# A change to a kernel

A Trainium2 kernel in Tile. Each change is traced through the code before it is run; then its result is given, and at the end why.

## The inputs

From the reference program:

~~~python
D_MODEL = 2048
BATCH = 1
SEQ = 256
DEPTH = 1
MEM_LEN = 256
D_MIX = 2 * D_MODEL
GM_WIDTH = D_MODEL // 2 * 2 // 2 * 2 // 2
GM_WIDTH = D_MIX // 2
GM_GROUPS = 4
GM_CHUNK = 128
SSM_WIDTH = D_MIX - GM_WIDTH
SSM_HEADDIM = 64
SSM_HEADS = SSM_WIDTH // SSM_HEADDIM
SSM_GROUPS = 8
SSM_STATE = 128
SSM_CONV = 4
SSM_CHUNK = 128
SSM_CONV_CH = SSM_WIDTH + 2 * SSM_GROUPS * SSM_STATE
IN_COLS = 2 * GM_WIDTH + SSM_WIDTH + SSM_CONV_CH + SSM_HEADS
XA_HEADS = 4
XA_HEADDIM = D_MODEL // XA_HEADS
D_FF = 5632
EPS = 1e-6
kernel_name = "hybrid_gmlp_ssd_macaron_memxattn"
_drawn_inputs = setup_inputs
def setup_inputs(seed: int = 0) -> dict:
    key = jax.random.key(seed)
    ks = jax.random.split(key, 32)
    f32 = jnp.float32
    def nrm(k, shape, scale):
        return jax.random.normal(k, shape, f32) * scale
    def gain(k, shape):
        return 1.0 + 0.1 * jax.random.normal(k, shape, f32)
    L = DEPTH
    dt0 = jnp.exp(jax.random.uniform(ks[12], (L, SSM_HEADS), f32) * (np.log(0.1) - np.log(0.001)) + np.log(0.001))
    dt_bias = dt0 + jnp.log(-jnp.expm1(-dt0))
    return {
        "x": nrm(ks[0], (BATCH, SEQ, D_MODEL), 1.0),
        "mem": nrm(ks[1], (BATCH, MEM_LEN, D_MODEL), 1.0),
        "ffn1_norm": gain(ks[2], (L, D_MODEL)),
        "ffn1_w_gu": nrm(ks[3], (L, D_MODEL, 2 * D_FF), D_MODEL ** -0.5),
        "ffn1_w_down": nrm(ks[4], (L, D_FF, D_MODEL), D_FF ** -0.5),
        "mix_norm": gain(ks[5], (L, D_MODEL)),
        "w_in": nrm(ks[6], (L, D_MODEL, IN_COLS), D_MODEL ** -0.5),
        "gm_v_norm": gain(ks[7], (L, GM_WIDTH)),
        "gm_w_s": nrm(ks[8], (L, GM_GROUPS, GM_CHUNK, GM_CHUNK), GM_CHUNK ** -0.5),
        "gm_b_s": gain(ks[9], (L, GM_GROUPS, GM_CHUNK)),
        "ssm_conv_w": nrm(ks[10], (L, SSM_CONV, SSM_CONV_CH), SSM_CONV ** -0.5),
        "ssm_conv_b": nrm(ks[11], (L, SSM_CONV_CH), 0.02),
        "ssm_dt_bias": dt_bias,
        "ssm_a_log": jnp.log(jax.random.uniform(ks[13], (L, SSM_HEADS), f32, 1.0, 16.0)),
        "ssm_d": gain(ks[14], (L, SSM_HEADS)),
        "ssm_norm": gain(ks[15], (L, SSM_WIDTH)),
        "w_out": nrm(ks[16], (L, D_MIX, D_MODEL), D_MIX ** -0.5),
        "xa_norm": gain(ks[17], (L, D_MODEL)),
        "mem_norm": gain(ks[18], (L, D_MODEL)),
        "xa_w_q": nrm(ks[19], (L, D_MODEL, D_MODEL), D_MODEL ** -0.5),
        "xa_w_kv": nrm(ks[20], (L, D_MODEL, 2 * D_MODEL), D_MODEL ** -0.5),
        "xa_w_o": nrm(ks[21], (L, D_MODEL, D_MODEL), D_MODEL ** -0.5),
        "ffn2_norm": gain(ks[22], (L, D_MODEL)),
        "ffn2_w_gu": nrm(ks[23], (L, D_MODEL, 2 * D_FF), D_MODEL ** -0.5),
        "ffn2_w_down": nrm(ks[24], (L, D_FF, D_MODEL), D_FF ** -0.5),
        "final_norm": gain(ks[25], (D_MODEL,)),
    }
def setup_inputs(seed=0):
    import zlib
    import numpy as np
    out = dict(_drawn_inputs(seed))
    spreads = {}
    factors = {'ssm_conv_b': 3.972, 'xa_norm': 7.312, 'mem_norm': 5.096, 'ffn2_norm': 6.719}
    for name, (base, spread) in spreads.items():
        noise = np.random.default_rng([zlib.crc32(name.encode()), seed]).standard_normal(out[name].shape)
        drawn = base * np.exp(spread * noise) if base else spread * noise
        out[name] = __import__('jax').numpy.asarray(drawn.astype(out[name].dtype))
    for name, factor in factors.items():
        out[name] = (out[name] * factor).astype(out[name].dtype)
    return out
~~~

## The kernel

This version passes the check below. Parts that the changes do not touch are left out, as marked.

~~~python
from contextlib import ExitStack
import concourse.bass as bass
import concourse.tile as tile
from concourse import mybir
from concourse.masks import make_identity
from concourse._compat import with_exitstack
F32 = mybir.dt.float32
F32R = mybir.dt.float32r
AF = mybir.ActivationFunctionType
ALU = mybir.AluOpType
AX = mybir.AxisListType
PSUM = bass.MemoryType.PSUM
DRAM = bass.MemoryType.DRAM
P = 128
D = 2048
S = 256
NT = S // P
DFF = 5632
GM = 2048
SSM = 2048
HEADS = 32
HD = 64
GROUPS = 8
REP = HEADS // GROUPS
CONV = 4
XH = 4
XD = D // XH
EPS = 1e-6
BIG = 3.0e38
NC = 512
KG = 4
KP = 2
LOG1P_TERMS = 9
C_FFN1, C_MIX, C_SSM, C_XA, C_MEM, C_FFN2 = (16 * i for i in range(6))
C_CW = 96
C_CB = C_CW + 128
C_GB = C_CB + 32
N_COLS = C_GB + 4
@with_exitstack
def hybrid_layer(ctx: ExitStack, tc: tile.TileContext, x, mem, w_gu1, w_dn1, w_in, w_s, w_out,
                 w_q, w_kv, w_o, w_gu2, w_dn2, cols, rows, gm_vn, fin, out):
    nc = tc.nc
    const = ctx.enter_context(tc.tile_pool(name="const", bufs=1))
    wraw = ctx.enter_context(tc.tile_pool(name="wraw", bufs=3))
    whigh = ctx.enter_context(tc.tile_pool(name="whigh", bufs=3))
    wlow = ctx.enter_context(tc.tile_pool(name="wlow", bufs=2))
    wsum = ctx.enter_context(tc.tile_pool(name="wsum", bufs=1))
    wshigh = ctx.enter_context(tc.tile_pool(name="wshigh", bufs=1))
    wslow = ctx.enter_context(tc.tile_pool(name="wslow", bufs=1))
    big = ctx.enter_context(tc.tile_pool(name="big", bufs=12))
    tmp = ctx.enter_context(tc.tile_pool(name="tmp", bufs=6))
    small = ctx.enter_context(tc.tile_pool(name="small", bufs=2))
    mm = ctx.enter_context(tc.tile_pool(name="mm", bufs=8, space=PSUM))
    dram = ctx.enter_context(tc.tile_pool(name="dram", bufs=1, space=DRAM))
    steps, put_off = [0], []
    def pe(ins):
        return tc.keep_in_program_order(ins)
    def matmul(out, lhsT, rhs, start=False, stop=False):
        return pe(nc.tensor.matmul(out, lhsT=lhsT, rhs=rhs, start=start, stop=stop))
    def transpose(out, in_, identity):
        return pe(nc.tensor.transpose(out=out, in_=in_, identity=identity))
    def later(fn, by=1):
        put_off.append((steps[0] + by, len(put_off), fn))
    def step(shut=False, of=1):
        steps[0] += of
        for job in sorted(put_off, key=lambda j: j[:2]):
            if job[0] <= steps[0] and not shut:
                put_off.remove(job)
                job[2]()
    def slot(shape, dtype, name):
        return big.tile(shape, dtype, name=name, tag="slot")
    def half_k(dtype, name):
        return tmp.tile([P, NC], dtype, name=name, tag="t2k")
    def side(name):
        return mm.tile([P, NC], F32, name=name, tag="bank")
    h = [const.tile([P, NT, NC], F32, name=f"h{n}") for n in range(4)]
    x_v = x.rearrange("(t p) d -> p t d", p=P)
    def x_load(i, queue=nc.sync):
        c = i * KP * P
        queue.dma_start(out=h[c // NC][:, :, c % NC:c % NC + KP * P], in_=x_v[:, :, c:c + KP * P])
    x_load(0, nc.scalar)
    col = const.tile([P, N_COLS], F32, name="col")
    nc.scalar.dma_start(out=col, in_=cols)
    x_load(2, nc.scalar)
    warm = const.tile([P, 1], F32, name="warm")
    nc.vector.memset(warm, 0.0)
    nc.scalar.activation(warm, warm, AF.Silu)
    rowb = const.tile([P, 3, HEADS], F32, name="rowb")
    nc.gpsimd.dma_start(out=rowb, in_=rows.rearrange("(o r) h -> o r h", o=1).broadcast_to([P, 3, HEADS]))
    ident = const.tile([P, P], F32, name="ident")
    make_identity(nc, ident)
    ones = const.tile([P, P], F32, name="ones")
    nc.gpsimd.memset(ones, 1.0)
    neghalf = const.tile([P, NT], F32, name="neghalf")
    nc.gpsimd.memset(neghalf, -0.5)
    pair = const.tile([2 * HEADS, HEADS], F32, name="pair")
    nc.gpsimd.tensor_tensor(out=pair, in0=ident[:2 * HEADS, :HEADS], in1=ident[:2 * HEADS, HEADS:2 * HEADS], op=ALU.add)
    PLAIN = {(0, 0): 0, (0, 1): 1, (1, 0): 2, (1, 1): 3}
    FOR_SUMS = {(0, 0): 0, (1, 0): 1, (1, 1): 2, (0, 1): 3}
    def load(w, r0, cs, at, fine=False):
        raw = wraw.tile([P, 2 * KP, NC], F32, name="raw")
# ... lines 102 to 118 left out
        return raw
    def behind(instructions):
        order = ExitStack()
        for ins in instructions:
            order.enter_context(tc.issue_after(ins))
        return order
    def high(pool, x, n):
        t = pool.tile([P, 2 * KP, NC], F32R, name="hi")
        nc.scalar.copy(out=t[:, :n], in_=x[:, :n])
        return t
    last_split = []
    def split_op(**kw):
        with behind(last_split):
            last_split[:] = [nc.vector.tensor_tensor(**kw).ins]
    def low(pool, x, hi, n):
        t = pool.tile([P, 2 * KP, NC], F32R, name="lo")
        split_op(out=t[:, :n], in0=x[:, :n], in1=hi[:, :n].bitcast(F32), op=ALU.subtract)
        return t
    def split(raw, fine=False):
        if not fine:
            hi = high(whigh, raw, 2 * KP)
            return hi, low(wlow, raw, hi, 2 * KP)
        hi = whigh.tile([P, 2 * KP, NC], F32R, name="hi")
        lo = wlow.tile([P, 2 * KP, NC], F32R, name="lo")
        for b in range(2 * KP):
            nc.scalar.copy(out=hi[:, b], in_=raw[:, b])
            split_op(out=lo[:, b], in0=raw[:, b], in1=hi[:, b].bitcast(F32), op=ALU.subtract)
        return hi, lo
    def split_sums(raw):
        t = wsum.tile([P, 4, NC], F32, name="sum")
        split_op(out=t[:, 0:2], in0=raw[:, 0:3:2], in1=raw[:, 3:4].broadcast_to([P, 2, NC]), op=ALU.add)
        split_op(out=t[:, 2], in0=t[:, 0], in1=raw[:, 2], op=ALU.add)
        split_op(out=t[:, 3], in0=t[:, 2], in1=raw[:, 1], op=ALU.add)
        hi = high(whigh, raw, 3)
        lo = low(wlow, raw, hi, 3)
        thi = high(wshigh, t, 4)
        tlo = low(wslow, t, thi, 4)
        return [(hi[:, i], lo[:, i]) for i in range(3)] + [(thi[:, i], tlo[:, i]) for i in range(4)]
    ready = {}
    def proj_tok(w, r0, xts, cs, evac, kts=D // P):
        n = kts // KP
        ps = {}
        for i in range(n):
            hi, lo = split(load(w, r0 + i * KP * P, cs, PLAIN))
            order = [(t, k) for k in range(KP) for t in range(NT)]
            if i in (0, n - 1):
                order.sort()
            for t, k in order:
                if t not in ps:
                    ps[t] = [side("acc") for _ in range(2)]
                kt = i * KP + k
                xh, xl = tokens(xts[i], k, t)
                first, last = kt == 0, kt == n * KP - 1
                for j in range(2):
                    matmul(ps[t][j], xh, hi[:, 2 * k + j], start=first)
                    matmul(ps[t][j], xh, lo[:, 2 * k + j])
                for j in range(2):
                    matmul(ps[t][j], xl, hi[:, 2 * k + j], stop=last)
                if last:
                    evac(t, ps[t])
            step()
    SOWN = {"m2": (2, 1), "m3": (7, 2), "m4": (3, 6)}
    SHARED = {"m1": (0, 0), "m6": (6, 5), "m5": (5, 3), "m7": (4, 4)}
    HOME = {(0, 0): "m2", (0, 1): "m3", (1, 0): "m4", (1, 1): "c11"}
    def tokens(x, k, t=None):
        f, n = (0, NT) if t is None else (t, 1)
        if len(x.shape) == 4:
            return tuple(x[:, i, 2 * k + f:2 * k + f + n].rearrange("p f s -> p (f s)") for i in range(2))
        return tuple(x[:, k, i * S + f * P:i * S + (f + n) * P] for i in range(2))
    def proj_sum(w, r0, xps, kinds, cs, mid, evac, order=None, fine=0):
        n = len(kinds)
        order = list(range(n)) if order is None else order
        s_at = [m for m, i in enumerate(order) if kinds[i] == "S"]
        c_at = [m for m, i in enumerate(order) if kinds[i] == "C"]
        banks = {}
        def product(name, pairs, stop):
            start = name not in banks
            if start:
                banks[name] = side("acc")
            seq = [x for ah, al, bh, bl in pairs for x in ((ah, bh), (ah, bl), (al, bh))]
            for m, (a, b) in enumerate(seq):
                matmul(banks[name], a, b, start=start and m == 0, stop=stop and m == len(seq) - 1)
        for m, i in enumerate(order):
            end = m == n - 1
            key = (id(w), r0, i, cs)
# ... lines 204 to 217 left out
            else:
                x = xps[i]
                with behind(xps.made[i] if m < fine else ()):
                    hi, lo = split(raw, m < fine)
                turns = [((t, j), range(KP)) for t, j in HOME]
                if m < fine:
                    turns = [((t, j), (k,)) for k in range(KP) for j in range(2) for t in range(NT)]
                for a, ((t, j), ks) in enumerate(turns):
                    name = HOME[t, j]
                    product(name, [(*tokens(x, k, t), hi[:, 2 * k + j], lo[:, 2 * k + j]) for k in ks],
                            m == (c_at[-1] if name == "c11" else n - 1))
                    if end and ks[-1] == KP - 1:
                        evac(t, j, banks[name])
                    if a == len(turns) // 2 - 1:
                        step(shut=s_at[0] <= m < s_at[-1], of=0.5)
                step(shut=s_at[0] - 1 < m < s_at[-1], of=0.5)
                continue
            step(shut=s_at[0] - 1 < m < s_at[-1])
    def proj_feat(w, xts, n0):
        ps = [side("acc").rearrange("p (c s) -> p c s", c=2) for _ in range(2)]
        for i in range(D // P // (2 * KP)):
            raw = wraw.tile([P, 2 * KP, NC], F32, name="raw")
            nc.sync.dma_start(out=raw, in_=w[2 * i * KP * P:2 * (i + 1) * KP * P, n0:n0 + NC].rearrange(
                "(k p) n -> p k n", p=P))
            hi, lo = split(raw)
            for k in range(2 * KP):
                kt = 2 * i * KP + k
# ... lines 245 to 250 left out
                for c in range(4):
                    cs = slice(c * P, (c + 1) * P)
                    o = ps[c // 2][:, c % 2, :]
                    matmul(o, hi[:, k, cs], xh, start=first and c % 2 == 0)
                    matmul(o, hi[:, k, cs], xl)
                    matmul(o, lo[:, k, cs], xh, stop=last and c % 2 == 1)
            step()
        return ps
    def sum_sq(ss, src):
        junk = half_k(F32, "junk")
        return nc.scalar.activation(junk, src, AF.Square, accum_out=ss)
    def rstd_of(ss, name, r=None):
        n = ss.shape[1]
        r = small.tile([P, n], F32, name=f"rstd_{name}", bufs=1) if r is None else r
        ms = small.tile([P, n], F32, name="ms")
        nc.vector.tensor_reduce(out=ms, in_=ss, axis=AX.X, op=ALU.add)
        nc.vector.tensor_scalar(out=ms, in0=ms, scalar1=1.0 / D, scalar2=EPS, op0=ALU.mult, op1=ALU.add)
        nc.gpsimd.tensor_tensor(out=r, in0=ms, in1=neghalf[:, :n], op=ALU.pow)
        return r
    def to_operand(srcs, dst, q, c0=None, of=None):
        of = q if of is None else of
        ps = side("tpose").rearrange("p (k s) -> p k s", k=2)
        for k in range(2):
            for t in range(NT):
                transpose(out=ps[:, k, t * P:(t + 1) * P],
                          in_=srcs[t][:, (of + k) * P:(of + k + 1) * P], identity=ident)
        if c0 is None:
            hi = nc.scalar.copy(out=dst[:, q:q + 2, :S], in_=ps)
            lo = nc.vector.tensor_tensor(out=dst[:, q:q + 2, S:], in0=ps,
                                         in1=dst[:, q:q + 2, :S].bitcast(F32), op=ALU.subtract)
        else:
            scs = [col[:, c0 + of + k:c0 + of + k + 1] for k in range(2)]
            for k in range(2):
                hi = nc.scalar.activation(dst[:, q + k, :S], ps[:, k, :], AF.Copy, scale=scs[k])
            for k in range(2):
                lo = nc.vector.scalar_tensor_tensor(out=dst[:, q + k, S:], in0=ps[:, k, :], scalar=scs[k],
                                                    in1=dst[:, q + k, :S].bitcast(F32),
                                                    op0=ALU.mult, op1=ALU.subtract)
        return hi.ins, lo.ins
    def operand_later(srcs, to, name, c0=None, by=1):
        def half(q):
            if q == 0:
                to.append(slot([P, KG, 2 * S], F32R, name))
            return to_operand(srcs, to[at], q, c0)
        at = len(to) + sum(1 for o in owed if o is to)
        owed.append(to)
        def first():
            owed.remove(to)
            assert len(to) == at
            half(0)
            later(lambda: half(2), by=0)
        later(first, by)
    owed = []
    class Pieces(dict):
        def __init__(self, kinds, name, donor=None):
            self.kinds, self.name, self.half, self.made, self.donor = kinds, name, None, {}, donor
        def add(self, srcs, q, c0):
            return self.put(len(self), srcs, q, c0)
        def home(self, at):
            kind, donor = self.kinds[at], self.donor
            if self.half is None and donor is not None and len(donor) == len(donor.kinds):
                self.half, donor.half = donor.half, None
            if kind == "S":
                dst = slot([P, 2, 8, P], F32R, self.name + "s")
            elif self.half is None:
                two = slot([P, 2, KP, 2 * S], F32R, self.name)
                dst, self.half = two[:, 0], two[:, 1]
            else:
                dst, self.half = self.half, None
            self[at] = dst
            return dst
        def put(self, at, srcs, q, c0):
            dst = self.home(at)
            if self.kinds[at] == "C":
                self.made[at] = to_operand(srcs, dst, 0, c0, q)
                return
            ps = side("tpose").rearrange("p (f s) -> p f s", f=4)
            for f in range(4):
                k, t = divmod(f, 2)
                transpose(out=ps[:, f], in_=srcs[t][:, (q + k) * P:(q + k + 1) * P], identity=ident)
            self.made[at] = self.sums(dst, ps, None if c0 is None else c0 + q)
        def sums(self, dst, ps, c0=None):
            a = half_k(F32, "forms").rearrange("p (f s) -> p f s", f=4)
            if c0 is None:
                nc.scalar.copy(out=a, in_=ps)
            else:
# ... lines 337 to 339 left out
            b = half_k(F32, "forms").rearrange("p (f s) -> p f s", f=4)
            nc.vector.tensor_tensor(out=b[:, 0:2], in0=a[:, 1:2].broadcast_to([P, 2, P]), in1=a[:, 0:4:3], op=ALU.subtract)
            nc.vector.tensor_tensor(out=b[:, 2], in0=a[:, 0], in1=b[:, 1], op=ALU.subtract)
            nc.vector.tensor_tensor(out=b[:, 3], in0=a[:, 2], in1=b[:, 2], op=ALU.subtract)
            for x, f0, f1 in ((a, 0, 4), (b, 4, 8)):
                hi = nc.scalar.copy(out=dst[:, 0, f0:f1], in_=x)
                lo = nc.vector.tensor_tensor(out=dst[:, 1, f0:f1], in0=x, in1=dst[:, 0, f0:f1].bitcast(F32),
                                             op=ALU.subtract)
            return hi.ins, lo.ins
        def later(self, srcs, c0=None, by=1):
            for q in (0, 2):
                later(lambda q=q: self.add(srcs, q, c0), by)
    class Normed:
        def __init__(self, name, c0, kinds=None, bys=None):
            self.bys = bys
            self.name, self.c0 = name, c0
            self.xts = [] if kinds is None else Pieces(kinds, f"xp_{name}")
            self.ss = small.tile([P, NT, 4], F32, name=f"ss_{name}", bufs=1)
            self.rstd = small.tile([P, NT], F32, name=f"rstd_{name}", bufs=1)
        def chunk(self, n, by=1):
            srcs = [h[n][:, t, :] for t in range(NT)]
            if isinstance(self.xts, Pieces):
                for i in (2 * n, 2 * n + 1):
                    later(lambda i=i: self.xts.put(i, srcs, i % 2 * KP, self.c0 + n * KG),
                          self.bys.get(i, by))
                later(lambda: self.stats(n), 3)
            else:
                operand_later(srcs, self.xts, f"xt_{self.name}{n}", self.c0 + n * KG, by)
                self.stats(n)
        def stats(self, n):
            for t in range(NT):
                sum_sq(self.ss[:, t, n:n + 1], h[n][:, t, :])
            if n == 3:
                rstd_of(self.ss, self.name, self.rstd)
    def axpy(y, a, x):
        return nc.vector.scalar_tensor_tensor(out=y, in0=x, scalar=a, in1=y, op0=ALU.mult, op1=ALU.add)
    def parts_of(banks):
        m1, m6, m5, m7 = banks
        a, z, y, y2 = (half_k(F32, "part") for _ in range(4))
        nc.scalar.copy(out=a, in_=m1)
        total(z, m6, a, ALU.subtract)
        total(y, m5, z)
        total(z, m7, z)
        total(y2, m7, y)
        return a, y, z, y2
    def add_sum(w, r0, xps, kinds, order, scale, done=None, each=None):
        for n in (0, 2):
            def mid(banks):
                m1, m6, m5, m7 = banks
                a, v, y = (half_k(F32, "part") for _ in range(3))
                nc.scalar.copy(out=a, in_=m1)
                total(v, m6, a, ALU.subtract)
                axpy(h[n][:, 0, :], scale, a)
                total(y, m5, v)
                total(v, m7, v)
                axpy(h[n + 1][:, 0, :], scale, y)
                total(y, m7, y)
                axpy(h[n][:, 1, :], -scale, v)
                axpy(h[n + 1][:, 1, :], scale, y)
            def evac(t, j, ps):
                ins = axpy(h[n + j][:, t, :], scale, ps)
                if each is not None:
                    each(n + j, t, ins)
            proj_sum(w, r0, xps, kinds[n // 2], (n * NC, (n + 1) * NC), mid, evac, order)
            if done is not None:
                done(n)
                done(n + 1)
    def total(out, a, b, op=ALU.add):
        nc.vector.tensor_tensor(out=out, in0=a, in1=b, op=op)
    def column_pair(w, xps, kinds, order, c, take):
        parts = {}
        def mid(banks):
            parts.update(enumerate(parts_of(banks)))
        def evac(t, j, ps):
            x = parts[2 * t + j]
            total(x, ps, x, ALU.subtract if (t, j) == (1, 0) else ALU.add)
            take(j, t, x)
        proj_sum(w, 0, xps, kinds, (c, c + NC), mid, evac, order)
    GU_KINDS, GU_ORDER = "CSCSCSCC", [0, 2, 1, 4, 3, 6, 5, 7]
    FIRST_KINDS, FIRST = "CCCCCSCC", [0, 2, 4, 6, 1, 3, 5, 7]
    DN_KINDS = {5: ("CCSCSCSCCC", None), 6: ("CCCCSCCSCCSS", [0, 1, 4, 2, 10, 3, 7, 5, 11, 6, 8, 9])}
    def ffn(nrm, w_gu, w_dn, done=None, each=None, fine=0):
        for c_from, c_to in ((0, 5), (5, 11)):
            kinds, turn = DN_KINDS[c_to - c_from]
            hts = Pieces(kinds, "hid", nrm.xts)
            for c in range(c_from, c_to):
                m = {}
                gs = []
                def mid(banks):
                    m["m1"], m["y"], m["z"], m["y2"] = parts_of(banks)
                def evac(t, j, ps):
                    g, u = (m["z"], m["y2"]) if t else (m["m1"], m["y"])
                    if j == 0:
                        total(g, ps, g, ALU.subtract if t else ALU.add)
                        nc.scalar.activation(g, g, AF.Silu, scale=nrm.rstd[:, t:t + 1])
                        return
                    total(u, ps, u)
                    nc.vector.scalar_tensor_tensor(out=g, in0=u, scalar=nrm.rstd[:, t:t + 1], in1=g,
                                                   op0=ALU.mult, op1=ALU.mult)
                    gs.append(g)
                if c == 0:
                    proj_sum(w_gu, 0, nrm.xts, FIRST_KINDS, (c * NC, DFF + c * NC), mid, evac, FIRST, fine)
                else:
                    proj_sum(w_gu, 0, nrm.xts, GU_KINDS, (c * NC, DFF + c * NC), mid, evac, GU_ORDER)
                hts.later(gs)
            last = c_to == 11
            add_sum(w_dn, c_from * NC, hts, (kinds, kinds), turn, 0.5, done if last else None, each if last else None)
    BYS = {4: 1, 6: 1.5, 5: 2.5, 7: 3}
    n1 = Normed("ffn1", C_FFN1, GU_KINDS)
    def first_load(i, fine=False):
        ready[id(w_gu1), 0, i, (0, DFF)] = load(w_gu1, i * KP * P, (0, DFF), PLAIN, fine)
# ... lines 451 to 457 left out
    def x_operand(i):
        n, q = i // 2, i % 2 * KP
        n1.xts.put(i, [h[n][:, t, :] for t in range(NT)], q, n1.c0 + n * KG)
    idle = const.tile([P, S], F32, name="idle")
    nc.vector.memset(idle, 0.0)
    def keep_busy(n):
        ps = side("idle")
        for i in range(n):
            matmul(ps[:, :S], idle[:, :P], idle, start=True, stop=True)
    keep_busy(3)
    x_operand(0)
    keep_busy(2)
    for i, by in ((2, 0.5), (4, 1), (6, 1.5), (1, 2), (3, 2.5), (5, 3), (7, 3.5)):
        later(lambda i=i: x_operand(i), by=by)
    for n in range(4):
        later(lambda n=n: n1.stats(n), by=4 + n / 2)
    MIX_KINDS = "CCCSCSCC"
    nx = Normed("mix", C_MIX, MIX_KINDS, {4: 1, 5: 1, 6: 2, 7: 2})
    ffn(n1, w_gu1, w_dn1, nx.chunk, fine=2)
    misc = wsum.tile([P, 4, NC], F32, name="sum").rearrange("p a n -> p (a n)")
    btok = misc[:, :1024].rearrange("p (g n) -> p g n", g=GROUPS)
    wst = misc[:, 1024:1536].rearrange("p (g t) -> p g t", g=4)
    rstd_b, upper, lim = misc[:, 1536:1792], misc[:, 1792:1920], misc[:, 1920:2048]
    misc2 = wshigh.tile([P, 4, NC], F32, name="hi").rearrange("p a n -> p (a n)")
    nc.gpsimd.memset(upper, 1.0)
    nc.gpsimd.affine_select(out=upper, in_=upper, pattern=[[1, P]], compare_op=ALU.is_ge, fill=0.0,
                            base=0, channel_multiplier=-1)
    nc.gpsimd.memset(lim, BIG)
    nc.gpsimd.affine_select(out=lim, in_=lim, pattern=[[1, P]], compare_op=ALU.is_ge, fill=-BIG,
                            base=0, channel_multiplier=-1)
    U0, V0, Z0, X0, B0, DT0 = 0, GM, 2 * GM, 2 * GM + SSM, 2 * GM + 2 * SSM, 2 * GM + 2 * SSM + 2048
    rstd = nx.rstd
    def spread_rstd():
        rb_ps = side("rb")
        for t in range(NT):
            diag = half_k(F32, "diag")
            nc.vector.tensor_scalar(out=diag[:, :P], in0=ident, scalar1=rstd[:, t:t + 1], scalar2=None, op0=ALU.mult)
            matmul(rb_ps[:, t * P:(t + 1) * P], ones, diag[:, :P], start=True, stop=True)
        nc.scalar.copy(out=rstd_b, in_=rb_ps[:, :S])
    later(spread_rstd, by=3)
    PAD = CONV - 1
    xin = [misc2[:, i * 260:i * 260 + PAD + S] for i in range(3)]
# ... lines 500 to 515 left out
    raw_dt = wraw.tile([P, KG, NC], F32, name="raw")
    raw_dt = raw_dt[:, 0, :].rearrange("p (k h) -> p k h", h=HEADS)
    nc.sync.dma_start(out=raw_dt, in_=w_in[:, DT0:DT0 + HEADS].rearrange("(k p) h -> p k h", p=P))
    def raw_dts():
        wd = whigh.tile([P, 2 * KP, NC], F32R, name="hi").rearrange("p a n -> p (a n)")[:, :2 * NC]
        wd = wd.rearrange("p (k h) -> p k h", h=2 * HEADS)
        nc.scalar.copy(out=wd[:, :, :HEADS], in_=raw_dt)
        nc.vector.tensor_tensor(out=wd[:, :, HEADS:], in0=raw_dt, in1=wd[:, :, :HEADS].bitcast(F32), op=ALU.subtract)
        pdt = side("dt")
        for k in range(D // P):
            x, i = nx.xts[k // KP], k % KP
            x = x[:, :, 2 * i:2 * i + 2].rearrange("p h f s -> p h (f s)") if len(x.shape) == 4 else \
                x[:, i].rearrange("p (h s) -> p h s", h=2)
            matmul(pdt[:2 * HEADS, :].rearrange("p (h s) -> p h s", h=2), wd[:, k, :], x,
                   start=(k == 0), stop=(k == D // P - 1))
        dtf = half_k(F32, "dtf")
        nc.scalar.copy(out=dtf[:2 * HEADS, :], in_=pdt[:2 * HEADS, :])
        later(lambda: make_dt(dtf))
    def make_dt(dtf):
        pdt = side("dt").rearrange("p (t h) -> p t h", t=NT)
        for t in range(NT):
            for i in range(2):
                matmul(pdt[:, t, :HEADS], dtf[:2 * HEADS, i * S + t * P:i * S + (t + 1) * P], pair,
                       start=(i == 0), stop=(i == 1))
        for t in range(NT):
            raw_ins = nc.vector.scalar_tensor_tensor(out=dt[:, t, :], in0=pdt[:, t, :HEADS], scalar=rstd[:, t:t + 1],
                                           in1=rowb[:, 0, :], op0=ALU.mult, op1=ALU.add)
        sp = [small.tile([P, NT, HEADS], F32, name=f"sp{i}", bufs=1) for i in range(3)]
        ex = small.tile([P, NT + 1, HEADS], F32, name="ex", bufs=1)
        nc.scalar.activation(ex[:, :NT, :], dt, AF.Abs)
        with behind([raw_ins.ins]):
            nc.vector.tensor_scalar(out=ex[:, NT, :], in0=rowb[:, 1, :], scalar1=-1.0, scalar2=None, op0=ALU.mult)
        nc.scalar.activation(ex, ex, AF.Exp, scale=-1.0)
        eabs, aexp = ex[:, :NT, :], ex[:, NT, :]
# ... lines 550 to 557 left out
        nc.vector.scalar_tensor_tensor(out=sp[2], in0=sp[2], scalar=1.0, in1=sp[0], op0=ALU.add, op1=ALU.mult)
        nc.vector.tensor_scalar(out=dt, in0=dt, scalar1=0.0, scalar2=None, op0=ALU.max)
        nc.vector.scalar_tensor_tensor(out=dt, in0=sp[2], scalar=2.0, in1=dt, op0=ALU.mult, op1=ALU.add)
        dta = sp[0]
        for t in range(NT):
            nc.vector.scalar_tensor_tensor(out=dta[:, t, :], in0=dt[:, t, :], scalar=-1.0, in1=aexp,
                                           op0=ALU.mult, op1=ALU.mult)
        later(lambda: make_cum(dta), by=4)
    dt = small.tile([P, NT, HEADS], F32, name="dt", bufs=1)
    cum = small.tile([P, NT, HEADS], F32, name="cum", bufs=1)
    ecum = small.tile([P, HEADS], F32, name="ecum", bufs=1)
    cum_rows = dram.tile([NT, HEADS * P], F32, name="cum_rows")
    def make_cum(dta):
        cts = []
        for t in range(NT):
            cps = side("cps")
            matmul(cps[:HEADS, :P], dta[:, t, :], upper, start=True, stop=True)
            ct = half_k(F32, "cumt")
            nc.scalar.copy(out=ct[:HEADS, :P], in_=cps[:HEADS, :P])
            nc.gpsimd.dma_start(out=cum_rows[t].rearrange("(h l) -> h l", h=HEADS), in_=ct[:HEADS, :P])
            cts.append(ct)
        later(lambda: cum_tokens(cts))
    def cum_tokens(cts):
        for t in range(NT):
            cps = side("cps")
            transpose(out=cps[:, :HEADS], in_=cts[t][:HEADS, :P], identity=ident[:HEADS, :HEADS])
            nc.vector.tensor_copy(out=cum[:, t, :], in_=cps[:, :HEADS])
        nc.scalar.activation(ecum, cum[:, 1, :], AF.Exp)
    bt = slot([P, GROUPS, S], F32, "bt")
    ctr = slot([P, GROUPS, S], F32, "ct")
    def b_tokens(q):
        ps = side("tpose")
        for i in range(4):
            transpose(out=ps[:, i * P:(i + 1) * P], in_=bt[:, q * 4 + i, :P], identity=ident)
        nc.any.tensor_copy(out=btok[:, q * 4:q * 4 + 4, :], in_=ps.rearrange("p (g n) -> p g n", n=P))
    for c in range(4):
        ps = proj_feat(w_in, nx.xts, B0 + c * NC)
        if c == 0:
            later(raw_dts)
        dst = bt if c < 2 else ctr
        for i in range(4):
            conv_silu(ps[i // 2][:, i % 2, :], 16 + c * 4 + i, dst[:, (c % 2) * 4 + i, :])
        if c < 2:
            later(lambda c=c: b_tokens(c), by=2)
    y = [slot([P, HEADS, HD], F32, f"y{t}") for t in range(NT)]
    def x_tokens(c, i0, xf):
        tps = side("tpose").rearrange("p (t k s) -> p t k s", t=NT, k=2)
        for t in range(NT):
            for i in range(2):
                transpose(out=tps[:, t, i, :], in_=xf[:, i, t * P:(t + 1) * P], identity=ident)
        for t in range(NT):
            h0 = (c * 4 + i0) * 2
            nc.any.tensor_copy(out=y[t][:, h0:h0 + 4, :],
                               in_=tps[:, t].rearrange("p k (h d) -> p (k h) d", d=HD))
    for c in range(4):
        ps = proj_feat(w_in, nx.xts, X0 + c * NC)
        for i0 in (0, 2):
            xf = half_k(F32, "xf").rearrange("p (k s) -> p k s", k=2)
            for i in range(2):
                conv_silu(ps[i0 // 2][:, i, :], c * 4 + i0 + i, xf[:, i, :])
            later(lambda c=c, i0=i0, xf=xf: x_tokens(c, i0, xf), by=2 + i0 // 2)
    def per_head(ap, n):
        return ap.unsqueeze(2).broadcast_to([P, ap.shape[1], n])
    dend = small.tile([P, HEADS], F32, name="dend", bufs=1)
    scan = {}
    def scan_start(t, j):
        hs = slice(j * 16, j * 16 + 16)
        if j == 0:
            scan["xdt"] = scan[f"xdt{t}"] = xdt = slot([P, HEADS, HD], F32, "xdt")
            nc.vector.tensor_tensor(out=xdt, in0=y[t], in1=per_head(dt[:, t, :], HD), op=ALU.mult)
            nc.vector.tensor_tensor(out=y[t], in0=y[t], in1=per_head(rowb[:, 2, :], HD), op=ALU.mult)
        dec = wshigh.tile([P, 16, P], F32, name="hi")
        nc.gpsimd.dma_start(
            out=dec.rearrange("p h l -> p (h l)"),
            in_=cum_rows[t:t + 1, j * 16 * P:(j + 1) * 16 * P].broadcast_to([P, 16 * P]))
        if t == 0:
            nc.vector.tensor_tensor(out=dend[:, hs], in0=dec[:, :, P - 1], in1=cum[:, t, hs], op=ALU.subtract)
        nc.vector.tensor_tensor(out=dec, in0=dec, in1=per_head(cum[:, t, hs], P), op=ALU.subtract)
        nc.vector.tensor_tensor(out=dec, in0=dec, in1=lim.unsqueeze(1).broadcast_to([P, 16, P]), op=ALU.min)
        nc.scalar.activation(dec, dec, AF.Exp)
        sc = side("scores").rearrange("p (g l) -> p g l", l=P)
        for i in range(4):
            matmul(sc[:, i, :], bt[:, j * 4 + i, t * P:(t + 1) * P], ctr[:, j * 4 + i, t * P:(t + 1) * P],
                   start=True, stop=True)
        dec4 = dec.rearrange("p (g r) l -> p g r l", r=REP)
        nc.vector.tensor_tensor(out=dec4, in0=dec4, in1=sc.unsqueeze(2).broadcast_to([P, 4, REP, P]),
                                op=ALU.mult)
        scan["dec"] = dec
    def scan_apply(t, j):
        dec, xdt = scan["dec"], scan["xdt"]
        for q in range(2):
            yp = side("yp").rearrange("p (h d) -> p h d", d=HD)
            for i in range(8):
                hh = q * 8 + i
                matmul(yp[:, i, :], dec[:, hh, :], xdt[:, j * 16 + hh, :], start=True, stop=True)
            ys = y[t][:, j * 16 + q * 8:j * 16 + q * 8 + 8, :]
            nc.vector.tensor_tensor(out=ys, in0=yp, in1=ys, op=ALU.add)
        if j == 0:
            return
        if t == 0:
            nc.scalar.activation(dend, dend, AF.Exp)
            nc.vector.tensor_tensor(out=xdt, in0=xdt, in1=per_head(dend, HD), op=ALU.mult)
            later(scan_states, by=2)
        else:
            for q in range(4):
                yo = side("yo")
                for i in range(2):
                    g = q * 2 + i
                    matmul(yo[:, i * S:(i + 1) * S], ctr[:, g, P:], scan["states"][:, g, :], start=True, stop=True)
                tq = half_k(F32, "yoff").rearrange("p (h d) -> p h d", d=HD)
                nc.vector.tensor_tensor(out=tq, in0=yo.rearrange("p (h d) -> p h d", d=HD),
                                        in1=per_head(ecum[:, q * 8:q * 8 + 8], HD), op=ALU.mult)
                ys = y[t][:, q * 8:q * 8 + 8, :]
                nc.vector.tensor_tensor(out=ys, in0=ys, in1=tq, op=ALU.add)
    def scan_states():
        scan["states"] = states = wslow.tile([P, GROUPS, REP * HD], F32, name="lo")
        xdt = scan["xdt0"]
        for q in range(4):
            st = side("st").rearrange("p (g d) -> p g d", g=2)
            for i in range(2):
                g = q * 2 + i
                matmul(st[:, i, :], btok[:, g, :], xdt[:, g * REP:(g + 1) * REP, :], start=True, stop=True)
            nc.any.tensor_copy(out=states[:, q * 2:q * 2 + 2, :], in_=st)
    wsr = half_k(F32, "wsr").rearrange("p (g s) -> p g s", g=4)
    nc.gpsimd.dma_start(out=wsr, in_=w_s.rearrange("g t s -> t g s"))
    def gate_weights():
        ps = side("tpose")
        for g in range(4):
            transpose(out=ps[:, g * P:(g + 1) * P], in_=wsr[:, g, :], identity=ident)
        nc.scalar.copy(out=wst, in_=ps.rearrange("p (g t) -> p g t", g=4))
        nc.gpsimd.affine_select(out=wst, in_=wst, pattern=[[0, 4], [1, P]], compare_op=ALU.is_ge, fill=0.0,
                                base=0, channel_multiplier=-1)
    later(gate_weights, by=2)
    v = [slot([P, 4, NC], F32, f"v{t}") for t in range(NT)]
    ss_v = small.tile([P, NT, 4], F32, name="ss_v", bufs=1)
    for i, (by, to) in enumerate(((5, 8), (8, 11), (14, 17), (17, 21))):
        later(lambda i=i: scan_start(i // 2, i % 2), by=by)
        later(lambda i=i: scan_apply(i // 2, i % 2), by=to)
    for c in (0, 2):
        def evac(t, ps):
            for j in range(2):
                nc.scalar.activation(v[t][:, c + j, :], ps[j], AF.Gelu_apprx_tanh, scale=rstd[:, t:t + 1])
                sum_sq(ss_v[:, t, c + j:c + j + 1], v[t][:, c + j, :])
        proj_tok(w_in, 0, nx.xts, (V0 + c * NC, V0 + (c + 1) * NC), evac)
    wss = []
    def mixed_weights():
        rstd_v = rstd_of(ss_v, "v")
        for t in range(NT):
            w1 = half_k(F32, "wss").rearrange("p (g t) -> p g t", g=4)
            nc.vector.tensor_scalar(out=w1, in0=wst, scalar1=rstd_v[:, t:t + 1], scalar2=None, op0=ALU.mult)
            wss.append(w1)
    def make_mixed(g):
        wn = half_k(F32, "wn")
        nc.gpsimd.dma_start(out=wn, in_=gm_vn[:, g * NC:(g + 1) * NC].broadcast_to([P, NC]))
        for t in range(NT):
            mx = side("mixed")
            matmul(mx, wss[t][:, g, :], v[t][:, g, :], start=True, stop=True)
            nc.vector.tensor_tensor(out=v[t][:, g, :], in0=mx, in1=wn, op=ALU.mult)
    mixed_weights()
    for g in range(4):
        later(lambda g=g: make_mixed(g), by=2 + g)
    OUT_KINDS = "CCCCSCSC", "SCSCSCSC"
    ats = Pieces(OUT_KINDS[0], "at")
    for c in (0, 2):
        gss = [[], []]
        def gate(j, t, g, x):
            nc.scalar.activation(g, x, AF.Gelu_apprx_tanh, scale=rstd[:, t:t + 1])
            nc.vector.scalar_tensor_tensor(out=g, in0=v[t][:, c + j, :],
                                           scalar=col[:, C_GB + c + j:C_GB + c + j + 1],
                                           in1=g, op0=ALU.add, op1=ALU.mult)
            gss[j].append(g)
        def evac(t, ps):
            for j in range(2):
                gate(j, t, half_k(F32, "gate"), ps[j])
        if c == 0:
            proj_tok(w_in, 0, nx.xts, (U0 + c * NC, U0 + (c + 1) * NC), evac)
        else:
            column_pair(w_in, nx.xts, MIX_KINDS, None, U0 + c * NC, lambda j, t, x: gate(j, t, x, x))
        for j in range(2):
            ats.later(gss[j], by=1 + j)
    ss_m = small.tile([P, NT, 4], F32, name="ss_m", bufs=1)
    for c in (0, 2):
        def take(j, t, g):
            nc.scalar.activation(g, g, AF.Silu, scale=rstd[:, t:t + 1])
            ys = y[t][:, (c + j) * 8:(c + j + 1) * 8, :].rearrange("p h d -> p (h d)")
            nc.vector.tensor_tensor(out=ys, in0=ys, in1=g, op=ALU.mult)
            sum_sq(ss_m[:, t, c + j:c + j + 1], ys)
# ... lines 745 to 747 left out
    def m_operand(c):
        gs = []
        for t in range(NT):
            ys = y[t][:, c * 8:c * 8 + 8, :].rearrange("p h d -> p (h d)")
            nc.vector.tensor_scalar(out=ys, in0=ys, scalar1=rstd_m[:, t:t + 1], scalar2=None, op0=ALU.mult)
            gs.append(ys)
        mts.later(gs, C_SSM + c * KG)
    for c in range(4):
        later(lambda c=c: m_operand(c), by=1 + c)
    XA_KINDS = "CCCCCSCS"
    na = Normed("xa", C_XA, XA_KINDS, {4: 1, 6: 1, 5: 1.5, 7: 2})
    class Both:
        made = {}
        def __getitem__(self, i):
            return ats[i] if i < 8 else mts[i - 8]
    add_sum(w_out, 0, Both(), ("CCCCCCSC" + OUT_KINDS[1], OUT_KINDS[0] + OUT_KINDS[1]), None, 1.0, na.chunk)
    def split_to(dst, src):
        nc.scalar.copy(out=dst[:, :, :S], in_=src)
        nc.vector.tensor_tensor(out=dst[:, :, S:], in0=src, in1=dst[:, :, :S].bitcast(F32), op=ALU.subtract)
    def prep_mem():
        ms = [slot([P, 4, NC], F32, f"mem{t}") for t in range(NT)]
        ss_mem = small.tile([P, NT, 4], F32, name="ss_mem", bufs=1)
        for t in range(NT):
            nc.gpsimd.dma_start(out=ms[t].rearrange("p c n -> p (c n)"), in_=mem[t * P:(t + 1) * P, :])
            for c in range(4):
                sum_sq(ss_mem[:, t, c:c + 1], ms[t][:, c, :])
        rstd_mem = rstd_of(ss_mem, "mem")
        for t in range(NT):
            nc.vector.tensor_scalar(out=ms[t], in0=ms[t], scalar1=rstd_mem[:, t:t + 1], scalar2=None, op0=ALU.mult)
        return ms
    MEM_KINDS = "CCCCCCSS"
    XA_ORDER, MEM_ORDER = [0, 1, 2, 3, 5, 4, 7, 6], [0, 1, 2, 3, 6, 4, 7, 5]
    qts, kts, mem_ts = [], [], Pieces(MEM_KINDS, "memt")
    def by_head(to, name):
        got = {}
        def take(j, t, x):
            got[j, t] = x
            if t == 1:
                operand_later([got[j, 0], got[j, 1]], to, name, by=1 + j / 2)
        return take
    for hd in (0, 2):
# ... lines 789 to 791 left out
        for c in ((0, 1), (2, 3))[hd // 2]:
            mem_ts.later([ms[t][:, c, :] for t in range(NT)], C_MEM + c * KG, by=2)
    lscale = small.tile([P, NT], F32, name="lscale", bufs=1)
    nc.vector.tensor_scalar(out=lscale, in0=na.rstd, scalar1=float(XD) ** -0.5, scalar2=None, op0=ALU.mult)
    pts = []
    def attend(hd, kt):
# ... lines 798 to 804 left out
        mx = small.tile([P, NT], F32, name="mx")
# ... lines 806 to 808 left out
        sm = small.tile([P, NT], F32, name="sm")
# ... lines 810 to 813 left out
        for t in range(NT):
            nc.vector.tensor_scalar(out=pr[:, t, :], in0=pr[:, t, :], scalar1=sm[:, t:t + 1], scalar2=None, op0=ALU.mult)
        later(lambda: turn_probs(hd, pr), by=1.5)
    def turn_probs(hd, pr):
        tps = side("tpose").rearrange("p (m s) -> p m s", m=2)
        for m in range(2):
            for t in range(NT):
                transpose(out=tps[:, m, t * P:(t + 1) * P], in_=pr[:, t, m * P:(m + 1) * P], identity=ident)
        if hd % 2 == 0:
            pts.append(slot([P, 2, 2, 2 * S], F32R, "pts"))
        split_to(pts[hd // 2][:, hd % 2], tps)
    for hd in (0, 2):
        column_pair(w_kv, mem_ts, MEM_KINDS, MEM_ORDER, hd * XD, by_head(kts, "kt"))
        for j in range(2):
            later(lambda hd=hd + j: attend(hd, kts[hd]), by=2 + j / 2)
    O_KINDS = "CCCSCSCC"
    ots = Pieces(O_KINDS, "ot")
    def weigh(hd, vv, q):
        op = side("o").rearrange("p (k s) -> p k s", k=2)
        for k in range(2):
            fs = slice((q * 2 + k) * P, (q * 2 + k + 1) * P)
            for m in range(NT):
                pt = pts[hd // 2][:, hd % 2, m, :]
                matmul(op[:, k, :], vv[:, m, 0, fs], pt[:, :S], start=(m == 0), stop=False)
                matmul(op[:, k, :], vv[:, m, 0, fs], pt[:, S:])
                matmul(op[:, k, :], vv[:, m, 1, fs], pt[:, :S], start=False, stop=(m == NT - 1))
        at = len(ots)
        dst = ots.home(at)
        if O_KINDS[at] == "C":
            split_to(dst, op)
        else:
            ots.sums(dst, op.rearrange("p k (t s) -> p (k t) s", t=NT))
    for hd in (0, 2):
        vvs = [slot([P, 2, 2, XD], F32R, "vv") for _ in range(2)]
        def take(j, m, x):
            nc.scalar.copy(out=vvs[j][:, m, 0, :], in_=x)
            nc.vector.tensor_tensor(out=vvs[j][:, m, 1, :], in0=x, in1=vvs[j][:, m, 0, :].bitcast(F32),
                                    op=ALU.subtract)
        column_pair(w_kv, mem_ts, MEM_KINDS, MEM_ORDER, D + hd * XD, take)
        for j in range(2):
            for q in range(2):
                later(lambda hd=hd, j=j, q=q, vv=vvs[j]: weigh(hd + j, vv, q), by=1 + j)
    n2 = Normed("ffn2", C_FFN2, GU_KINDS, BYS)
    add_sum(w_o, 0, ots, (O_KINDS, O_KINDS), None, 1.0, n2.chunk)
    ss_f = small.tile([P, NT, 4], F32, name="ss_f", bufs=1)
# ... lines 859 to 861 left out
    def finish(n, t, added):
        if n not in fws:
            fws[n] = half_k(F32, "fw")
            nc.gpsimd.dma_start(out=fws[n], in_=fin[:, n * NC:(n + 1) * NC].broadcast_to([P, NC]))
        squares = sum_sq(ss_f[:, t, n:n + 1], h[n][:, t, :])
        if n < 2 or t == 0:
            nc.vector.tensor_tensor(out=h[n][:, t, :], in0=h[n][:, t, :], in1=fws[n], op=ALU.mult)
        if n == 2:
            pre[t] = small.tile([P, 1], F32, name=f"pre{t}", bufs=1)
# ... lines 871 to 874 left out
        if t:
            with behind([added.ins, squares.ins]):
                scale_first.pop()()
        r = small.tile([P, 1], F32, name=f"rstd_f{t}", bufs=1)
        ms = small.tile([P, 1], F32, name="ms")
        nc.vector.tensor_scalar(out=ms, in0=ss_f[:, t, 3:4], scalar1=1.0 / D, scalar2=pre[t], op0=ALU.mult, op1=ALU.add)
        nc.gpsimd.tensor_tensor(out=r, in0=ms, in1=neghalf[:, :1], op=ALU.pow)
        def scale(m):
            o = h[m][:, t, :]
            if m < 2:
                nc.scalar.mul(o, o, r)
            elif t:
                nc.vector.scalar_tensor_tensor(out=o, in0=o, scalar=r, in1=fws[m], op0=ALU.mult, op1=ALU.mult)
            else:
                nc.vector.tensor_scalar(out=o, in0=o, scalar1=r, scalar2=None, op0=ALU.mult)
            queue = nc.sync if m > 1 else nc.scalar if t else nc.gpsimd
            queue.dma_start(out=o_v[:, t, m * NC:(m + 1) * NC], in_=o)
        def scale_all():
            for m in (3, 0, 2, 1):
                scale(m)
# ... lines 895 to 898 left out
    ffn(n2, w_gu2, w_dn2, each=finish)
    assert not put_off
def kernel(**inputs):
    import numpy as np
# ... lines 903 to 905 left out
    def per_partition(v):
        return np.ascontiguousarray(v.reshape(-1, P).T)
# ... lines 908 to 919 left out
    args = {k: nc.dram_tensor(f"in_{k}", v.shape, mybir.dt.from_np(v.dtype), kind="ExternalInput").ap()
            for k, v in arrays.items()}
    out = nc.dram_tensor("out_0", (S, D), F32, kind="ExternalOutput").ap()
    with tile.TileContext(nc) as tc:
        hybrid_layer(tc, *args.values(), out)
    r = run_bass_kernel_spmd(nc, [{f"in_{k}": v for k, v in arrays.items()}], core_ids=[0])
    return r.results[0]["out_0"].reshape(1, S, D)
~~~

## The check

Each version is built for the chip and then run in the instruction-level simulator with its race detector on. The run must end, and the outputs must be finite and agree with the reference within bounds. A version can fail by a data race, a semaphore race, a deadlock, NaN or inf, wrong values, a read of memory that it has not written, or a refusal by the build. The simulator fills memory that was never written with NaN and refuses most reads of bytes that still belong to an earlier tile. Tile gives a tile its slot at its first write; tiles of one tag take their slots in the order in which the code first writes them, while other ready work may be reordered; a deadlock over slots is found when the kernel is built.

## Change 1, to the kernel above

~~~diff
--- before.py
+++ after.py
@@ -620,29 +620,37 @@
         return ap.unsqueeze(2).broadcast_to([P, ap.shape[1], n])
     dend = small.tile([P, HEADS], F32, name="dend", bufs=1)
     scan = {}
-    def scan_start(t, j):
-        hs = slice(j * 16, j * 16 + 16)
+    def scan_op(**kw):
+        with behind(last_split):
+            nc.vector.tensor_tensor(**kw)
+    def scan_inputs(t, j):
         if j == 0:
-            scan["xdt"] = scan[f"xdt{t}"] = xdt = slot([P, HEADS, HD], F32, "xdt")
-            nc.vector.tensor_tensor(out=xdt, in0=y[t], in1=per_head(dt[:, t, :], HD), op=ALU.mult)
-            nc.vector.tensor_tensor(out=y[t], in0=y[t], in1=per_head(rowb[:, 2, :], HD), op=ALU.mult)
-        dec = wshigh.tile([P, 16, P], F32, name="hi")
+            scan["xdt"] = scan[f"xdt{t}"] = slot([P, HEADS, HD], F32, "xdt")
+            scan_op(out=scan["xdt"], in0=y[t], in1=per_head(dt[:, t, :], HD), op=ALU.mult)
+        else:
+            scan_op(out=y[t], in0=y[t], in1=per_head(rowb[:, 2, :], HD), op=ALU.mult)
+    def scan_load(t, j):
+        scan["dec"] = dec = wshigh.tile([P, 16, P], F32, name="hi")
         nc.gpsimd.dma_start(
             out=dec.rearrange("p h l -> p (h l)"),
             in_=cum_rows[t:t + 1, j * 16 * P:(j + 1) * 16 * P].broadcast_to([P, 16 * P]))
+    def scan_decay(t, j):
+        dec, hs = scan["dec"], slice(j * 16, j * 16 + 16)
         if t == 0:
-            nc.vector.tensor_tensor(out=dend[:, hs], in0=dec[:, :, P - 1], in1=cum[:, t, hs], op=ALU.subtract)
-        nc.vector.tensor_tensor(out=dec, in0=dec, in1=per_head(cum[:, t, hs], P), op=ALU.subtract)
-        nc.vector.tensor_tensor(out=dec, in0=dec, in1=lim.unsqueeze(1).broadcast_to([P, 16, P]), op=ALU.min)
+            scan_op(out=dend[:, hs], in0=dec[:, :, P - 1], in1=cum[:, t, hs], op=ALU.subtract)
+        scan_op(out=dec, in0=dec, in1=per_head(cum[:, t, hs], P), op=ALU.subtract)
+    def scan_limit(t, j):
+        dec = scan["dec"]
+        scan_op(out=dec, in0=dec, in1=lim.unsqueeze(1).broadcast_to([P, 16, P]), op=ALU.min)
         nc.scalar.activation(dec, dec, AF.Exp)
+    def scan_scores(t, j):
+        dec = scan["dec"]
         sc = side("scores").rearrange("p (g l) -> p g l", l=P)
         for i in range(4):
             matmul(sc[:, i, :], bt[:, j * 4 + i, t * P:(t + 1) * P], ctr[:, j * 4 + i, t * P:(t + 1) * P],
                    start=True, stop=True)
         dec4 = dec.rearrange("p (g r) l -> p g r l", r=REP)
-        nc.vector.tensor_tensor(out=dec4, in0=dec4, in1=sc.unsqueeze(2).broadcast_to([P, 4, REP, P]),
-                                op=ALU.mult)
-        scan["dec"] = dec
+        scan_op(out=dec4, in0=dec4, in1=sc.unsqueeze(2).broadcast_to([P, 4, REP, P]), op=ALU.mult)
     def scan_apply(t, j):
         dec, xdt = scan["dec"], scan["xdt"]
         for q in range(2):
@@ -657,7 +665,7 @@
         if t == 0:
             nc.scalar.activation(dend, dend, AF.Exp)
             nc.vector.tensor_tensor(out=xdt, in0=xdt, in1=per_head(dend, HD), op=ALU.mult)
-            later(scan_states, by=2)
+            later(scan_states, by=1)
         else:
             for q in range(4):
                 yo = side("yo")
@@ -690,9 +698,22 @@
     later(gate_weights, by=2)
     v = [slot([P, 4, NC], F32, f"v{t}") for t in range(NT)]
     ss_v = small.tile([P, NT, 4], F32, name="ss_v", bufs=1)
-    for i, (by, to) in enumerate(((5, 8), (8, 11), (14, 17), (17, 21))):
-        later(lambda i=i: scan_start(i // 2, i % 2), by=by)
-        later(lambda i=i: scan_apply(i // 2, i % 2), by=to)
+    for t, j, first_input, at in ((0, 0, 4, (1, 3, 5, 7, 8)), (0, 1, None, (8, 10, 11, 12, 14)),
+                                  (1, 0, 16, (14, 15, 17, 19, 20)), (1, 1, None, (20, 22, 23, 24, 26))):
+        if first_input is not None:
+            later(lambda t=t: scan_inputs(t, 0), by=first_input)
+            later(lambda t=t: scan_inputs(t, 1), by=first_input + 2)
+        order = [scan_load, scan_decay, scan_limit, scan_scores, scan_apply]
+        if j or t:
+            order, at = order[1:], at[1:]
+        if (t, j) != (1, 1):
+            n = divmod(2 * t + j + 1, 2)
+            order, at = order + [scan_load], at + at[-1:]
+            turns = list(zip(order[:-1], at)) + [(lambda _t, _j, n=n: scan_load(*n), at[-1])]
+        else:
+            turns = list(zip(order, at))
+        for fn, by in turns:
+            later(lambda fn=fn, t=t, j=j: fn(t, j), by=by)
     for c in (0, 2):
         def evac(t, ps):
             for j in range(2):
~~~

### Trace

1. The diff, in its order.
 - `scan_op` is new: a VectorE `tensor_tensor` inside `behind(last_split)`.
 - `scan_start` is cut into `scan_inputs` (an `xdt` tile of tag "slot"; `y[t]`), `scan_load` (`dec` in `wshigh`, DMA from `cum_rows`), `scan_decay` (`dend`, `cum`), `scan_limit` (`lim`, Exp) and `scan_scores` (one PSUM bank).
 - `scan_states` is put off by 1 instead of 2.
 - The loop that registers the jobs has new turns, and the last apply moves from 21 to 26.

2. The registration loop by hand, with R as the step count at that point.
 - (0,0): inputs at 4 and 6; `at` becomes (1,3,5,7,8,8). `zip(order[:-1], at)` gives load 1, decay 3, limit 5, scores 7, apply 8. The extra entry is `scan_load(0,1)` at 8.
 - (0,1): the first element of each list is dropped: decay 10, limit 11, scores 12, apply 14, `scan_load(1,0)` 14.
 - (1,0): inputs 16 and 18; decay 15, limit 17, scores 19, apply 20, `scan_load(1,1)` 20.
 - (1,1): decay 22, limit 23, scores 24, apply 26.
 - The lambdas bind `fn`, `t`, `j` and `n` as defaults, so late binding does not bite.

3. Does a load ever replace `scan["dec"]` before its apply reads it? At 8, 14 and 20 both are due together. `step` sorts by `(due, len(put_off))`, and apply was registered just before the load with `put_off` growing, so apply runs first. `wshigh` has one buffer; the new `dec` is first written by the DMA, which waits for the old tile's release after the apply matmuls. Order is kept.

4. Which `xdt` does each apply see? `xdt0` is set at 4 and read at 8 and 14. Apply (0,1) multiplies it by `dend` and puts off `scan_states` to 15, which reads `scan["xdt0"]`. `xdt1` is set at 16, and applies at 20 and 26 read it. `scan["states"]` is set at 15, before its read at 26. Names agree.

5. Is `y[t]` complete and scaled in the right order? The last `x_tokens` jobs are due at R+2 and R+3; `xdt0` reads `y[0]` at 4. The scaling by `rowb[:, 2, :]` comes at 6, after that read and before the first `ys` addition at 8. For t=1 the steps are 16, 18, 20. The arithmetic matches the old one.

6. `scan_load(0,0)` moved from 5 to 1. `cum_rows` is written by `make_cum`: `raw_dts` at 5 steps into the B projections, `make_dt` 6, `make_cum` 10, `cum_tokens` 11. Four `proj_feat` calls of 4 steps for B and four for X put R at 32, so both `cum_rows` and `cum` exist. The previous `wshigh` tile is `misc2`, which holds `xin`; `conv_silu`'s body is partly left out, but its calls all stand before R. `dend` columns 0:16 are written at 3 and 16:32 at 10, before the Exp at 14.

7. Slots of tag "slot", 12 in all. `nx.xts` with "CCCSCSCC" takes 3 for six C and 2 for two S: 5. With `bt`, `ctr`, `y0`, `y1`, `v0`, `v1` that is 11, and `xdt0` makes 12. Does `xdt1` find a slot at 16? `scan_states` at 15 is the last reader of `xdt0`, and it stands earlier in the code. That closes, and explains the change from 2 to 1.

8. The scan now overlaps `ats`. V takes 16 steps and U with c=0 takes 8, so `ats.later` is called at R+24. Its jobs fall at 25 (two C pieces, one slot) and 26 (two C pieces, one slot). At 25 `bt` has had its last read, scores at 24, so the new tile takes that slot: 12 in use again.

9. At 26, which comes first, the `ats` puts or apply (1,1)? At R+24 only apply (1,1) remains in `put_off`, so the `ats` jobs carry keys 1 to 4, while apply's key is about 26. The puts run first. Live at that moment: 5 of `nx`, `ctr`, `y0`, `y1`, `v0`, `v1`, `xdt1`, the first `ats` slot: 12. The second `ats` slot must wait for `ctr` or `xdt1`, both released only by apply (1,1), later in the code. Is that a cycle?

10. Following it: `to_operand` issues transposes on TensorE into a `tpose` bank; they read the gate tiles, not `dst`. Only the ScalarE copy and VectorE subtraction wait for the slot. Apply's matmuls follow the transposes in program order and need `dec`, `xdt1`, `ctr`, `states` and banks. Banks: four HOME accumulators of the U column pair plus two held `tpose` banks make 6 of 8, so `yp` and `yo` rotate through the other two. Their VectorE additions carry no `behind` edge to the blocked copy, and being ready they can be placed ahead of it. Apply allocates no "slot" tile, so first-write order within the tag is not disturbed. No instruction of apply needs the blocked write, so no cycle forms; the copy is merely late.

11. The `yoff` tiles in tag "t2k" (6 buffers): the j=0 gate tiles are read at 25 and the j=1 gate tiles by the transposes just before apply. `wss` ended with `make_mixed` at 21. The four `yoff` tiles are consumed one after another, so this tag has room.

12. Single-buffer tiles against the U column pair (c=2). `misc` in `wsum` (`lim` last read at 23, `btok` at 15), `dec` in `wshigh` and `states` in `wslow` (both at 26) must end before `split_sums` writes those tags. MIX_KINDS has its first S at m=3; m=0 ends at 25, m=1 at 26, m=2 at 27. `shut=s_at[0] - 1 < m < s_at[-1]` is false for m up to 2, so apply (1,1) runs at the end of m=1. The middle of `proj_sum` is left out, but the printed order leaves one whole item between.

13. `scan_op` adds edges to the most recent split on VectorE. That split stands earlier in the code, its `wlow` slot depends only on earlier matmuls, and `scan_op` does not update `last_split`. The edge points backward, to a split that waits only for earlier work, so it closes no loop here. It is a NoSync edge on the same engine, and data dependencies are still tracked by Tile, so no wait is lost. The Trainium skill warns, on the VectorE page, that a same-engine read after write needs its semaphore; the decay, limit, Exp and multiply chain on `dec` keeps tracked accesses.

14. Operands: GpSimd touches only SBUF and DRAM; `scan_scores` reads one PSUM input, `sc`, which stays within the PSUM page's limit of one PSUM tensor input. Shapes are those of the old lines.

15. Weighing: no definite fault was met. The riskiest new access is the second `ats` slot at 26, requested before apply (1,1) frees `ctr` and `xdt1`; it closes because apply's instructions depend on the transposes and not on `dst`. The late end at 26 clears `split_sums` at m=3. The forecast is a pass, with the residual risk being a slot deadlock at build.

Verdict before the run: it passes the check (chance of passing: 80 in 100).

### Result

The version passed the check.

## Why change 1 passed

A near version read memory that it had not written, or went out of bounds:

~~~text
RuntimeError: Attempt to read data for sbuf tensor y0_6400 (id: 758) accessed memory that's potentially conflicting with
  - hid_3133 (line 71, id: 396)
~~~

From that version to this one:

~~~diff
--- before.py
+++ after.py
@@ -699,9 +699,9 @@
     v = [slot([P, 4, NC], F32, f"v{t}") for t in range(NT)]
     ss_v = small.tile([P, NT, 4], F32, name="ss_v", bufs=1)
-    for t, j, first_input, at in ((0, 0, 2, (1, 4, 5, 6, 8)), (0, 1, None, (8, 10, 11, 12, 14)),
-                                  (1, 0, 16, (14, 15, 17, 18, 20)), (1, 1, None, (20, 22, 23, 24, 26))):
+    for t, j, first_input, at in ((0, 0, 4, (1, 3, 5, 7, 8)), (0, 1, None, (8, 10, 11, 12, 14)),
+                                  (1, 0, 16, (14, 15, 17, 19, 20)), (1, 1, None, (20, 22, 23, 24, 26))):
         if first_input is not None:
             later(lambda t=t: scan_inputs(t, 0), by=first_input)
-            later(lambda t=t: scan_inputs(t, 1), by=first_input + 1)
+            later(lambda t=t: scan_inputs(t, 1), by=first_input + 2)
         order = [scan_load, scan_decay, scan_limit, scan_scores, scan_apply]
         if j or t:
~~~

The tightest spot is the first read of `y[0]`. With R the step count where the loop registers its jobs, the last `x_tokens` jobs (`c=3`) use `by=2 + i0 // 2`. They fall due at R+2 (heads 24 to 27) and R+3 (heads 28 to 31). `scan_inputs(0, 0)` reads all 32 heads of `y[0]` into `xdt`.

The rule comes from the code: `step` runs jobs sorted by due step and then registration index, and that fixes the traced order. A read traced before the write cannot wait for it. Here `first_input` is 4, so both writes are already traced.

The near version had 2. At R+2 the job `x_tokens(3, 0)` ran first by its lower index. `scan_inputs(0, 0)` then read heads 28 to 31, which are written only at R+3. The message fits: `y0` was read where the slot still conflicts with `hid`. That heads 28 to 31 are the bytes refused is worked out from the code; the message does not name them. The original kernel was protected by `scan_start` at 5.

The other edited numbers do not bear on this. Moving the second input from +1 to +2 and the decay and scores steps leaves the order on each tile the same.

On a chip. No chip run of this version is shown, and a pass in the simulator leaves that open.

The trace in hindsight. The forecast was right. Step 5 decided it: the writes at R+2 and R+3 against the read at 4 is the margin the near version lost. Step 15 ranked the late "slot" request at 26 as riskiest instead.

Step 7 is false in "explains the change from 2 to 1". With `by=2`, `scan_states` would be due at 16 with index 12, since 12 jobs remain in `put_off` during apply (0,1). `scan_inputs(1, 0)` is due at 16 with index 16, so the states would still run first.

The counts of 12 slots, the 8-step `proj_tok` calls and index 26 for the last apply recount correctly. The pass settles the slot doubt of steps 9 and 10 for the build. Steps 6 and 12 lean partly on left-out bodies of `conv_silu` and `proj_sum`.

To carry over. When deferred jobs are moved earlier, list the due step and registration index of every job that fills the tile for the moved whole-tile read, and check that this read is traced after the last of them and before the jobs that overwrite the tile.
